# A change to a kernel

A Trainium2 kernel in raw Bass. Each change is traced through the code before it is run; then its result is given, and at the end why.

## The inputs

From the reference program:

~~~python
D_MODEL = 1024
BATCH = 1
SEQ = 512
DEPTH = 1
N_HEADS = 8
HEAD_DIM = 64
N_KV_GROUPS = 2
HEADS_PER_GROUP = N_HEADS // N_KV_GROUPS
ATTN_WIDTH = N_HEADS * HEAD_DIM
KV_WIDTH = N_KV_GROUPS * HEAD_DIM
CMP_BLOCK = 32
CMP_STRIDE = 16
CMP_HIDDEN = 128
SEL_BLOCK = 64
SEL_TOP = 16
WINDOW = 512
Q_CHUNK = 64
FORCE_BONUS = 1.0e4
NEG_INF = -1.0e30
CONV_CH = 512
CONV_WIDTH = 31
FFN_DIM = 2816
FFN_CONV_WIDTH = 3
NORM_EPS = 1e-6
IN_SIZES = (ATTN_WIDTH, KV_WIDTH, KV_WIDTH, KV_WIDTH, KV_WIDTH, KV_WIDTH, KV_WIDTH,
            3 * N_HEADS, 2 * CONV_CH, 2 * D_MODEL)
N_IN = sum(IN_SIZES)
DEPTH_2 = 2
GRID_W = 64
Q_BLOCK = 128
EPS = 1e-6
ROPE_THETA = 10000.0
A_HEADS = 8
A_KV_HEADS = 2
A_GROUPS = A_HEADS // A_KV_HEADS
A_Q = A_HEADS * HEAD_DIM
A_KV = A_KV_HEADS * HEAD_DIM
A_OUT = A_Q
B_HEADS = 8
B_NOPE = 64
B_ROPE = 32
B_V = 64
B_Q_LORA = 256
B_KV_LORA = 128
B_OUT = B_HEADS * B_V
C_HEADS = 16
C_KV_HEADS = 4
C_GROUPS = C_HEADS // C_KV_HEADS
WINDOW_2 = 128
def setup_inputs(seed=0):
    out = dict(first_inputs(seed))
    for name, value in second_inputs(seed + 1).items():
        if name != "x":
            out[name + "_2"] = value
    return out
def setup_inputs(seed=0):
    import zlib
    import numpy as np
    out = dict(_drawn_inputs(seed))
    spreads = {}
    factors = {'cmp_pe_k': 8.0,
     'cmp_pe_v': 2.926,
     'conv_dw_b': 3.756,
     'conv_ln_g': 2.813,
     'conv_ln_b': 7.92,
     'ffn_dw_b': 4.115,
     'norm_w_2': 8.0,
     'ada_b_2': 4.52,
     'a_q_norm_2': 8.0,
     'a_k_norm_2': 8.0,
     'b_q_lora_norm_2': 8.0,
     'b_kv_lora_norm_2': 8.0,
     'b_w_uq_2': 3.18,
     'b_w_uk_2': 3.374,
     'c_sink_2': 8.0,
     'final_norm_2': 2.842}
    for name, (base, spread) in spreads.items():
        noise = np.random.default_rng([zlib.crc32(name.encode()), seed]).standard_normal(out[name].shape)
        drawn = base * np.exp(spread * noise) if base else spread * noise
        out[name] = __import__('jax').numpy.asarray(drawn.astype(out[name].dtype))
    for name, factor in factors.items():
        out[name] = (out[name] * factor).astype(out[name].dtype)
    return out
~~~

## The kernel

This version passes the check below. Parts that the changes do not touch are left out, as marked.

~~~python
from contextlib import ExitStack
import numpy as np
import concourse.bass as bass
from concourse import mybir
F32 = mybir.dt.float32
F32R = mybir.dt.float32r
I32 = mybir.dt.int32
ACT = mybir.ActivationFunctionType
ALU = mybir.AluOpType
AX_X = mybir.AxisListType.X
P = 128
T = 512
TT = T // P
D = 1024
DC = D // P
EPS = 1e-6
NEG = -1.0e30
HEADS = 8
HD = 64
CMP_BLOCK, CMP_STRIDE = 32, 16
NCMP = (T - CMP_BLOCK) // CMP_STRIDE + 1
NCP = 32
TAPS = 31
CONV_CH = 512
CC = CONV_CH // P
# ... lines 26 to 31 left out
UNITS = (
# ... lines 33 to 50 left out
UNIT = {u: n for n, u in enumerate(UNITS)}
NU = len(UNITS)
WS = 5
# ... lines 54 to 66 left out
PREP_K = {12: 0, 13: 1, 20: 2, 24: 3}
PREP_Q = {11: 0, 13: 1, 21: 2, 25: 3}
PREP_R = {10: 0, 19: 1}
# ... lines 70 to 76 stand in the diff
def c_heads(p):
    a = p // 4 * 8 + p % 4
    return a, a + 4
def c_slope(h):
    return 2.0 ** (-8.0 * (h + 1) / C_HEADS)
def order_up(i):
    return i // 2 + (i % 2) * FC
RAW_BANKS, BIAS_BANK = (0, 1, 2), (3,)
# ... lines 85 to 90 stand in the diff
ADA_UP = 2 * FC - ADA_AT
def fa_first(i):
    return (i - 20) // 2 if 20 <= i < 36 and i % 2 == 0 else None
# ... lines 94 to 96 left out
class Signal:
    def __init__(self, sem, name, known, found):
        self.sem, self.name, self.known, self.found, self.n = sem, name, known, found, 0
    def up(self, key, by=1):
        self.n += by
        self.found[(self.name, key)] = self.n
        return self.sem, by
    def at(self, key):
        return self.sem, self.known.get((self.name, key), 1)
class Banks:
    def __init__(self, tiles, signals, known, found):
        self.tiles, self.signals, self.known, self.found = tiles, signals, known, found
        self.last, self.turn = {}, {}
    def take(self, pe, pool, key):
        n = self.turn.get(pool, 0)
        self.turn[pool] = n + 1
        b = pool[n % len(pool)]
        if b in self.last:
            name, step = self.known.get(("freed", self.last[b]), ("sq_ready", "x"))
            pe.wait_ge(*self.signals[name].at(step))
        self.last[b] = key
        self.found[("bank", key)] = b
        return self.tiles[b]
    def of(self, key):
        return self.tiles[self.known.get(("bank", key), 0)]
    def freed(self, key, signal, step):
        self.found[("freed", key)] = (signal.name, step)
LIN, SC, TR, OB = (0, 1), (2, 3), (4, 5), (6, 7)
WIDE = LIN + SC
H_BANKS = (6, 7)
UP, CACT = (0, 1, 2, 3, 6, 7), (4, 5)
Q_BANKS = (1, 2, 0, 3)
N_FILL, N_S, N_O = (0,), (1, 2), (3, 6)
EOUT_BANKS, EOUT_REST = (0, 1, 2), (3, 0, 1, 2)
AB_FILL_BANK, AB_S, AB_O = (0,), (1, 2), (3, 6)
C_FILL, C_S, C_T, C_O, C_R = (0, 3), (1, 2), (4, 5), (6,), (7,)
def program(nc, d, out, known):
    found = {}
    ctx = ExitStack()
    with ctx:
        def sb(name, cols, dt=F32):
            return ctx.enter_context(nc.sbuf_tensor(name, [P] + list(cols), dt))
# ... lines 139 to 142 left out
        bank = Banks([ctx.enter_context(nc.psum_tensor(f"bank{b}", [P, 512], F32)) for b in range(8)],
                     signals, known, found)
        with nc.sbuf_tensor("h_first", [P, 16 * T], F32) as h_use:
# ... lines 146 to 148 left out
        with nc.sbuf_tensor("first", [P, 16 * T], F32) as first_use:
# ... lines 150 to 157 left out
        whi = sb("whi", [WS, D], F32R)
        with nc.sbuf_tensor("raw", [P, WS, D], F32) as raw:
            pass
        wlo = sb("wlo", [WS, D], F32R)
# ... lines 162 to 164 left out
        nmax, rsum, rinv = sb("nmax", [192]), sb("rsum", [192]), sb("rinv", [192])
        XB, AB = DC * T, 18048
        xbuf = sb("xbuf", [XB])
        with nc.sbuf_tensor("arena", [P, AB], F32) as arena:
# ... lines 169 to 175 left out
        xT = xbuf[:].rearrange("p (c t) -> p c t", c=DC)
        place = [0]
        def area(n, at=None):
# ... lines 179 to 184 left out
        def col(name, i=0, n=1):
            return cols[:, COLS[name][0] + i:COLS[name][0] + i + n]
# ... lines 187 to 194 left out
        distc = area(TT * NCP)
# ... lines 196 to 202 left out
        cp = area(768).rearrange("p (s n) -> p s n", s=3)
# ... lines 204 to 226 left out
        spread2 = area(T)
# ... lines 228 to 237 left out
        eckv, ekr = area(T), area(T)
# ... lines 239 to 261 left out
        rsb = hs[:, 0, :]
        shr = sb("shr", [2, DC, 2], F32R)
        rawb = statf[:, 340:346]
# ... lines 265 to 286 left out
        landed = [signal(f"landed{r}") for r in range(WS)]
        w_hi = signal("w_hi")
        w_split = signal("w_split")
        unit_done = signal("unit_done")
        pe_did = signal("pe_did")
# ... lines 292 to 294 left out
        sq_ready = signal("sq_ready")
        act_did = signal("act_did")
# ... lines 297 to 300 left out
        dve_did = signal("dve_did")
        sm_ready = signal("sm_ready")
        pool_did = signal("pool_did")
        stored = signal("stored")
# ... lines 305 to 315 left out
        def ab_scale(p, half, qt, n=1):
# ... lines 317 to 319 left out
        def c_window(qt):
            k0 = max(qt - 1, 0)
            return k0, min(qt + 1, TT - 1) - k0 + 1
        def pt_cols(p, half, qt):
            k0, nk = c_window(qt)
# ... lines 325 to 328 left out
        def p3c(i, half, sink=0):
# ... lines 330 to 335 left out
        def _(pe):
            mm = nc.tensor.matmul
            def h_parts(k):
                return hhi[:, k, :], hlo[:, k, :]
            def y_parts(k):
                return yhi(k), ylo(k)
            def unit(name, i, src=h_parts, first=None, inline=True, pool=WIDE, extra=None):
                u = UNIT[(name, i)]
                s = u % WS
                state = {}
                def piece(k):
                    if k == 0:
                        pe.wait_ge(w_split.sem, u + 1)
                        state["b"] = bank.take(pe, pool, (name, i))
                    if first:
                        pe.wait_ge(*first(k))
                    b = state["b"]
                    hi, lo = src(k)
                    for part, (w, x) in enumerate(((whi, hi), (whi, lo), (wlo, hi))):
                        m = mm(b[:, :], w[:, s, k * P:(k + 1) * P], x,
                               start=(k == 0 and part == 0), stop=(k == DC - 1 and part == 2))
                    if extra:
                        m = extra(k, s)
                    if k == DC - 1:
                        m.then_inc(*unit_done.up(u))
                if inline:
                    for k in range(DC):
# ... lines 363 to 373 stand in the diff
                def first_extra(k, s):
                    if k == 4:
# ... lines 376 to 378 left out
                    return bias(tag, layer, 0, k, s)
# ... lines 380 to 392 left out
            def sums(name, c, n, src=None, ready=None, pool=TR):
                pe.wait_ge(*(ready(c) if ready else sq_ready.at((name, c))))
                if c == 0:
                    bank.take(pe, pool, (name, "sum"))
                b = bank.tiles[found[("bank", (name, "sum"))]]
# ... lines 398 to 405 left out
            def sums_part(name, b, part, at=0):
                if part == 0:
                    pe.wait_ge(*dve_did.at((name, "acc", DC - 2)))
                    src = sq_sum[name]
                else:
                    pe.wait_ge(*sq_ready.at((name, DC - 1)))
                    src = sqt[:, known.get(("sqslot", (name, DC - 1)), 0), :]
                for tt in range(TT):
                    m = mm(b[:, at + tt:at + tt + 1], src[:, tt * P:(tt + 1) * P], ones[:, 0:1],
                           start=(part == 0 and at + tt == 0), stop=(part == 1), skip_group_check=True)
                return m
            def sums_once(name, part=None, pool=TR):
                for x in (0, 1) if part is None else (part,):
                    b = bank.take(pe, pool, (name, "sum")) if x == 0 else bank.tiles[found[("bank", (name, "sum"))]]
                    m = sums_part(name, b, x)
                if x:
                    m.then_inc(*pe_did.up((name, "sum")))
            def spread(name, c0, pool=TR, at=0):
                pe.wait_ge(*dve_did.at((name, "stat")))
                b = bank.take(pe, pool, (name, "spread"))
                for tt in range(TT):
                    m = mm(b[:, tt * P:(tt + 1) * P], stat[:, c0, at + tt:at + tt + 1].to_broadcast([P, P]),
                           ident[:, :], start=True, stop=True)
                m.then_inc(*pe_did.up((name, "spread")))
            def norm(name, c0=0):
                stats(name, DC)
                spread(name, c0)
            def n_scores(s):
                i, b, qt = n_steps[s]
# ... lines 435 to 439 left out
                banks = [bank.take(pe, N_S, ("S", "N", s, half)) for half in range(2)]
# ... lines 441 to 460 left out
                b = bank.tiles[found[("bank", ("O", "N", s // TT))]]
# ... lines 462 to 477 left out
            def cmp_scores(qt):
# ... lines 479 to 486 left out
                m.then_inc(*s_done.up(("cmp", qt)))
            def cmp_turn(qt):
                pe.wait_ge(*dve_did.at(("cmp", "p", qt)))
# ... lines 490 to 492 left out
                m.then_inc(*pt_done.up(("cmp", qt)))
            def cmp_values(i):
                pe.wait_ge(*ptc.at(("cmp", TT - 1)))
# ... lines 496 to 511 left out
                b = bank.tiles[found[("bank", ("conv", i))]]
# ... lines 513 to 606 left out
            for i in range(2 * FC):
                part = unit("up", i, src=y_parts, first=(lambda k: dve_did.at(("n2lo", k))) if i == 0 else None,
                            inline=False, pool=UP)
# ... lines 610 to 624 left out
            def down_rows(i):
                pe.wait_ge(w_split.sem, UNIT[("down", i)] + 1)
                pe.wait_ge(*dve_did.at(("fa", i)))
            for part in (2, 3, 7), (6, 4, 5, 1, 0):
                for i in range(2):
# ... lines 630 to 636 left out
                    if n == 0:
                        m.then_inc(*unit_done.up(UNIT[("down", i)]))
            for i in range(2, LATE):
# ... lines 640 to 642 left out
                m.then_inc(*unit_done.up(UNIT[("down", i)]))
# ... lines 644 to 646 left out
                b = bank.tiles[found[("bank", ("fe", "sum"))]]
# ... lines 648 to 656 left out
            for n in range(DC):
                for i in range(LATE if n >= 2 else FC - 1, FC):
                    m = down_block(i, n)
                    if n == DC - 1:
                        m.then_inc(*unit_done.up(UNIT[("down", i)]))
                    elif i == FC - 1:
                        m.then_inc(*pe_did.up(("down", n)))
            def head_sums(c):
                pe.wait_ge(*sq_ready.at(("qk", c)))
                if c == 0:
                    bank.take(pe, TR, ("qk", "sum"))
                b = bank.tiles[found[("bank", ("qk", "sum"))]]
                for tt in range(TT):
                    m = mm(b[:, tt * 10 + 2 * c:tt * 10 + 2 * c + 2],
                           sqt[:, known.get(("sqslot", ("qk", c)), 0), tt * P:(tt + 1) * P], sel2[:, :],
                           start=(c == 0 and tt == 0), stop=(c == 4), skip_group_check=True)
                m.then_inc(*pe_did.up(("qk", "sum", c)))
            raw_units("e", 0, RAW_E, raw_e, double_sums, lambda: spread("e", 0, at=TT))
            unit("ekr", 0, first=lambda k: dve_did.at(("e", "h", k)), pool=TR)
            spread("f", 0)
            sums("cq", 0, 2)
            sums("cq", 1, 2)
            for c in range(5):
                unit(*(("eq", c) if c < 4 else ("ek", 0)), pool=E_BANKS)
                if c == 0:
# ... lines 682 to 684 left out
            unit("ev", 0, pool=E_BANKS)
# ... lines 686 to 739 left out
                b = bank.tiles[found[("bank", ("O", "AB", p))]]
# ... lines 741 to 761 left out
            def key_prep(j):
                b = bank.take(pe, C_R, ("KN", j))
                mm(b[:, :], uk[:, j * P:(j + 1) * P], eckv[:, :], start=True, stop=True).then_inc(*pe_did.up(("KN", j)))
# ... lines 765 to 775 left out
            eout = {}
            for i in range(n + 4):
# ... lines 778 to 798 left out
                for j, k0, k1 in EOUT_FIRST.get(i, ()):
                    if k0 == 0:
                        eout[j] = unit("eout", j, src=e_parts, first=lambda k: dve_did.at(("ey", k)), inline=False,
                                       pool=EOUT_BANKS)
                    for k in range(k0, k1):
                        eout[j](k)
            for j in range(len(eout)):
                eout[j](DC - 1)
            for i in range(len(eout), DC):
                unit("eout", i, src=e_parts, pool=EOUT_REST)
            raw_units("o", 1, RAW_O, raw_o, lambda part: sums_once("o", part), lambda: spread("o", 0))
            for i in range(len(RAW_O), DC):
                unit("oq", i, first=(lambda k: dve_did.at(("o", "h", k))) if i == len(RAW_O) else None,
                     pool=TR if i == len(RAW_O) else O_BANKS)
            for i in range(2):
                unit("ok", i, pool=O_BANKS)
            for i in range(2):
                unit("ov", i, pool=O_BANKS)
            turn_unit("ov", 0, otmp[:, 0, :])
            unit("og", 0, pool=C_FILL[1:])
            turn_unit("ov", 1, otmp[:, 1, :])
            def c_scores(i):
                p, qt = c_steps[i]
                k0, nk = c_window(qt)
                banks = [bank.take(pe, C_S, ("S", i, half)) for half in range(2)]
# ... lines 824 to 838 left out
            def c_values(i):
# ... lines 840 to 849 left out
                for kt in (qt - 1,) if qt < TT - 1 else (qt - 1, qt):
                    q0 = max(kt - 1, 0)
                    nq = min(kt + 1, TT - 1) - q0 + 1
                    for half in range(2):
                        g = p // 4 * 2 + half
                        m = mm(b[64 * half:64 * half + 64, q0 * P:(q0 + nq) * P], ov[:, kt, g * HD:(g + 1) * HD],
                               pt_c(p, half, kt, q0 - kt + 1, nq), start=(kt == 0), stop=(kt == TT - 1),
                               skip_group_check=True)
# ... lines 858 to 863 stand in the diff
                    c_scores(i)
                if i < n - TT:
                    part = unit("og", i // TT + 1, inline=False, pool=C_FILL) if i % TT == 0 else part
                    for k in range(3 * (i % TT), min(3 * (i % TT) + 3, DC)):
                        part(k)
                if 2 <= i < n + 2:
# ... lines 870 to 877 stand in the diff
        def _(pool):
            g = nc.gpsimd
            g.memset(ident[:, :], 0.0).then_inc(*pool_did.up("ident0"))
            g.memset(ones[:, :], 1.0).then_inc(*pool_did.up("ones"))
            g.memset(sel2[:, :], 0.0).then_inc(*pool_did.up("sel0"))
            pool.wait_ge(*pool_did.at("sel0"))
            g.memset(sel2[0:64, 0:1], 1.0).then_inc(*pool_did.up("sel1"))
            g.memset(sel2[64:128, 1:2], 1.0).then_inc(*pool_did.up("sel2"))
# ... lines 886 to 899 stand in the diff
                    split(u // WS, u % WS)
                if end // WS > turn:
                    with pool.Fori(turn, end // WS, 1) as at:
                        for s in range(WS):
                            split(at, s)
                for u in range(max(end // WS * WS, first), end):
                    split(u // WS, u % WS)
            def split_part(u, part):
                s = u % WS
                if part == 0:
                    pool.wait_ge(landed[s].sem, u // WS * 16 + 16)
# ... lines 911 to 919 stand in the diff
                p, qt = c_steps[i]
                pool.wait_ge(*dve_did.at(("C", "rinv", i)))
# ... lines 922 to 924 left out
                        .then_inc(*p_norm.up(("C", i, half)))
            def c_sink(i):
# ... lines 927 to 934 stand in the diff
            for i in range(len(c_steps)):
                c_norm(i)
                if i + 3 < len(c_steps):
                    c_sink(i + 3)
# ... lines 939 to 944 stand in the diff
            def load(turn, s, wait):
                if wait:
                    sp.wait_ge(unit_done.sem, turn * WS + (s + 1 - WS))
                u = turn * WS + s
                src = d["w"][bass.ds(u, 1)] if wait else d["w"][u:u + 1]
                sp.dma_start(raw[:, s, :], src.rearrange("a p n -> (a p) n")).then_inc(landed[s].sem, 16)
            load(0, 0, False)
            for c in range(0, DC, 2):
                sp.dma_start(xT[:, c, :], d["xT"][c]).then_inc(*xload[c].up(0, 16))
            load(0, 1, False)
            sp.dma_start(cols[:, DC:], d["cols"][:, DC:]).then_inc(*loaded.up("cols", 16))
            for s in range(2, WS):
                load(0, s, False)
            with sp.Fori(1, NU // WS, 1) as turn:
                for s in range(WS):
# ... lines 960 to 969 stand in the diff
            sqn = [0]
            def square(name, c, src, ready, scale=1.0):
# ... lines 972 to 984 left out
                A(sqt[:, s, :], src, ACT.Square, scale=scale).then_inc(*sq_ready.up((name, c)))
# ... lines 986 to 993 left out
            def raw_high(tag, c, src, gain, ready):
                act.wait_ge(*ready)
                A(src(c)[0], xT[:, c, :], ACT.Copy, scale=gain).then_inc(*act_did.up((tag, "rhi", c)))
            def rms_copy(tag):
                act.wait_ge(*pe_did.at((tag, "spread")))
                A(rsb, bank.of((tag, "spread"))[:, :], ACT.Copy).then_inc(*act_did.up((tag, "rsb")))
            def raw_add(unit_, x):
                act.wait_ge(*dve_did.at((*unit_, "scaled")))
                b = bank.of(unit_)[:, :]
                A(b, b, ACT.Identity, bias=rawb[:, x:x + 1]).then_inc(*act_did.up((*unit_, "added")))
                act.wait_ge(*act_did.at((*unit_, "added")))
            def h_high(name, first=0, n=DC, shift=None):
                for c in range(first, n):
                    act.wait_ge(*dve_did.at((name, "hs", c)))
                    if shift is None:
                        A(hhi[:, c, :], h_bank(c), ACT.Copy).then_inc(*act_did.up((name, "hhi", c)))
# ... lines 1010 to 1012 left out
            for c in range(1, DC, 2):
                act.dma_start(xT[:, c, :], d["xT"][c]).then_inc(*xload[c].up(0, 16))
# ... lines 1015 to 1017 left out
            for c in range(DC):
# ... lines 1019 to 1022 left out
                if c == 0:
                    A(bank.tiles[ACC_BANK][:, :], xT[:, c, :], ACT.Square).then_inc(*act_did.up(("n1", "sq0")))
# ... lines 1025 to 1029 left out
            act.dma_start(distc, d["distc"]).then_inc(*tables_load.up("dist", 16))
# ... lines 1031 to 1060 left out
            for i in range(4):
                if i == 2:
                    act.wait_ge(*dve_did.at("cubic"))
                    A(gel[:, 0, 256:256 + 4 * NCP], gel[:, 0, 128:128 + 4 * NCP], ACT.Tanh,
                      scale=0.7978845608028654).then_inc(*act_did.up("gelu"))
# ... lines 1066 to 1182 left out
            def ffn_conv(i):
# ... lines 1184 to 1186 left out
                A(ua[:, i % 4, :], bank.of(("up", i))[:, :], ACT.Identity,
                  scale=col("ffw", order_up(i) * 3 + 2), bias=col("ffb", order_up(i)))\
# ... lines 1189 to 1276 left out
            A(qkr[:, 8, :], ek, ACT.Copy).then_inc(*act_did.up("ekhi"))
            gate_tanh("ega", 1)
            gate_tanh("ega", 2)
            def ab_exp(s):
                p, qt = ab_steps[s]
                for half in range(2):
                    x = n_col(p, half, qt)
                    act.wait_ge(*sm_ready.at(("AB", s)))
                    A(abp[:, s % 3, half, :], abp[:, s % 3, half, :], ACT.Exp, bias=nmax[:, x:x + 1],
                      scale=ab_scale(p, half, qt), accum_out=rsum[:, x:x + 1]).then_inc(*p_ready.up(("AB", s, half)))
# ... lines 1287 to 1294 left out
            def prep_copy(name, i, dst, rows):
                act.wait_ge(*pe_did.at((name, i)))
                A(dst, bank.of((name, i))[0:rows, :], ACT.Copy).then_inc(*act_did.up((name, i)))
                bank.freed((name, i), act_did, (name, i))
            def prep_high(name, j, to):
# ... lines 1300 to 1302 left out
                A(to[j % 2][0], bank.of((name, j))[:, :], ACT.Copy).then_inc(*act_did.up((name, j)))
            n = len(ab_steps)
            for i in range(n + 7):
# ... lines 1306 to 1318 left out
                if i - 3 in PREP_R:
                    j = PREP_R[i - 3]
                    act.wait_ge(*dve_did.at(("QR", j, "rope")))
                    A(QR[j][0], QRraw[j], ACT.Copy).then_inc(*act_did.up(("QR", j, "hi")))
                if i == KEY_ROPE + 3:
                    act.wait_ge(*dve_did.at(("KR", "rope")))
                    A(KR[0], ekr[:, :], ACT.Copy).then_inc(*act_did.up(("KR", "hi")))
                if i % 2 and i < 2 * len(AB_FILL):
                    gate_tanh(*AB_FILL[i // 2])
                if i >= 8 and (i - 8) % TT == 0:
                    p = (i - 8) // TT
                    act.wait_ge(*dve_did.at(("AB", "y", p)))
                    A(yhi(p) if p < 4 else qkr[:, p - 4, :], sqt[:, p % 2, :], ACT.Copy, scale=0.5)\
                        .then_inc(*act_did.up(("AB", "yhi", p)))
# ... lines 1333 to 1338 stand in the diff
            act.dma_start(distC, d["distC"]).then_inc(*tabload.up("distC", 16))
            for i in range(DC):
                if i < len(RAW_O):
                    raw_add(RAW_O[i], 3 + i)
                evac("oq", i, yhi(i), scale=col("qsc", i))
# ... lines 1344 to 1352 left out
            def og_evac(i):
                act.wait_ge(*unit_done.at(UNIT[("og", i)]))
                if i >= 3:
                    act.wait_ge(*dve_did.at(("C", "y", i - 3)))
                A(osg[:, i % 3, :], bank.of(("og", i))[:, :], ACT.Tanh, scale=0.5).then_inc(*act_did.up(("og", i)))
            def c_exp(i):
                p, qt = c_steps[i]
                for half in range(2):
                    x = c_col(p, half, qt)
                    act.wait_ge(*sm_ready.at(("C", i, half)))
                    act.wait_ge(*pool_did.at(("C", "sink", i)))
                    A(p3c(i, half, 1), p3c(i, half, 1), ACT.Exp, bias=nmax[:, x:x + 1],
                      scale=-1.0, accum_out=rsum[:, x:x + 1]).then_inc(*p_ready.up(("C", i, half)))
            def c_copy(i):
                p, qt = c_steps[i]
                k0, nk = c_window(qt)
# ... lines 1369 to 1376 left out
            for i in range(n + 5):
# ... lines 1378 to 1383 left out
                if i >= 8 and (i - 8) % TT == 0:
                    p = (i - 8) // TT
                    act.wait_ge(*dve_did.at(("C", "y", p)))
# ... lines 1387 to 1393 stand in the diff
            def link(ins):
                ins.then_inc(*dve_did.up(("link", dve_did.n)))
                dve.wait_ge(dve_did.sem, dve_did.n)
# ... lines 1397 to 1400 left out
            def inverse_root(y, b, n, key=None):
                v, t = b[:, 128:128 + n], b[:, 192:192 + n]
                if key in ROOTS:
                    V.reciprocal(t, v).then_inc(*dve_did.up((key, "square")))
                    dve.wait_ge(*act_did.at((key, "root")))
# ... lines 1406 to 1417 left out
            def add_square(name, c):
                x = sqt[:, known.get(("sqslot", (name, c)), 0), :]
                dve.wait_ge(*sq_ready.at((name, c)))
# ... lines 1421 to 1425 left out
            def raw_low(tag, c, src, gain):
                hi, lo = src(c)
                dve.wait_ge(*act_did.at((tag, "rhi", c)))
                V.scalar_tensor_tensor(lo, xT[:, c, :], gain, hi.bitcast(F32), ALU.mult, ALU.subtract)\
# ... lines 1430 to 1437 stand in the diff
            def h_split(name, src, gain, shift=None, first=0, n=DC + 1):
                dve.wait_ge(*pe_did.at((name, "spread")))
                b = bank.of((name, "spread"))
                for c in range(first, n):
                    if c < DC:
                        if c >= 2:
                            dve.wait_ge(*dve_did.at((name, "h", c - 2)))
                        V.scalar_tensor_tensor(h_bank(c), src(c), gain(c), b[:, :], ALU.mult, ALU.mult)\
# ... lines 1446 to 1448 left out
                    if c >= 1:
                        k = c - 1
                        dve.wait_ge(*act_did.at((name, "hhi", k)))
                        if shift is None:
                            V.tensor_tensor(hlo[:, k, :], h_bank(k), hhi[:, k, :].bitcast(F32),
                                            ALU.subtract).then_inc(*dve_did.up((name, "h", k)))
# ... lines 1455 to 1458 left out
            def raw_split(tag, units, x, gain, shift):
                src = lambda c: xT[:, c, :]
# ... lines 1461 to 1476 left out
            for c in range(DC):
# ... lines 1478 to 1481 left out
                if c and c < DC - 1:
                    acc = bank.tiles[ACC_BANK][:, :]
                    dve.wait_ge(*act_did.at(("n1", "sq0")))
                    dve.wait_ge(*sq_ready.at(("n1", c)))
# ... lines 1486 to 1494 left out
            def conv_scale(i):
                dve.wait_ge(*unit_done.at(UNIT[("conv", i)]))
                dve.wait_ge(*act_did.at(("n1", "rsb")))
# ... lines 1498 to 1506 left out
            TAPS_FIRST = (1, 1, 4, 1)
            steps = [(k, c) for c in range(CC) for k in range(TAPS - 1, TAPS - 1 - TAPS_FIRST[c], -1)]
# ... lines 1509 to 1518 left out
            def taps(n):
                for k, c in steps[:n]:
                    tap(k, c)
                del steps[:n]
# ... lines 1523 to 1626 left out
            def n_max(s):
# ... lines 1628 to 1630 left out
                for half in range(2):
# ... lines 1632 to 1634 left out
                    V.tensor_tensor_reduce(np_[:, s % 3, half, 0:L], bank.of(("S", "N", s, half))[:, 0:L],
                                           dist[:, T - L:T], -n_slope(i + 4 * half), 3.0e38, ALU.add, ALU.min,
                                           nmax[:, x:x + 1]).then_inc(*sm_ready.up(("N", s, half)))
# ... lines 1638 to 1655 left out
            def n_add_cmp(i):
                dve.wait_ge(*act_did.at(("cmp", "o", i)))
                V.tensor_tensor(nacc(i), nacc(i), ncmp(i), ALU.add).then_inc(*dve_did.up(("N", "o", i)))
            def o_low(i):
                dve.wait_ge(*act_did.at(("ohi", i)))
# ... lines 1661 to 1677 stand in the diff
                r = rinv[:, x:x + 8]
                dve.wait_ge(*p_ready.at(("cmp", qt)))
                link(V.tensor_reduce(rsum[:, x:x + 8], c3, AX_X, ALU.add))
# ... lines 1681 to 1685 left out
                V.tensor_tensor(c3, c3, r.unsqueeze(2).to_broadcast([P, HEADS, NCP]), ALU.mult)\
                    .then_inc(*dve_did.up(("cmp", "p", qt)))
# ... lines 1688 to 1711 left out
            def low_z(c):
                dve.wait_ge(*act_did.at(("zhi", c)))
                V.scalar_tensor_tensor(ylo(4 + c), cacc[:, c, :], 0.5, yhi(4 + c).bitcast(F32),
                                       ALU.mult, ALU.subtract).then_inc(*dve_did.up(("y", 4 + c)))
            n = len(n_steps)
            for i in range(n + 7):
# ... lines 1718 to 1725 left out
                if i >= 7 and (i - 7) % TT == 0 and i < n + 7:
                    n_out((i - 7) // TT)
                if i + 1 in N_HIGH:
# ... lines 1729 to 1736 stand in the diff
            var_rstd()
            for c in range(CC):
                scale_z(c)
# ... lines 1740 to 1743 left out
            def merged_low(i):
                dve.wait_ge(*act_did.at(("mhi", i)))
                V.scalar_tensor_tensor(hlo[:, i, :], merged[:, i, :], 0.5, hhi[:, i, :].bitcast(F32),
                                       ALU.mult, ALU.subtract).then_inc(*dve_did.up(("m", i)))
            for i in range(DC):
                dve.wait_ge(*unit_done.at(UNIT[("y", i)]))
# ... lines 1750 to 1763 left out
            for i in range(DC):
                dve.wait_ge(*unit_done.at(UNIT[("wout", i)]))
# ... lines 1766 to 1772 left out
                V.scalar_tensor_tensor(ylo(i), xT[:, i, :], col("n2g", i), yhi(i).bitcast(F32),
                                       ALU.mult, ALU.subtract).then_inc(*dve_did.up(("n2lo", i)))
# ... lines 1775 to 1792 left out
            def fa_low(i):
                dve.wait_ge(*act_did.at(("fhi", i)))
                V.scalar_tensor_tensor(hlo[:, i % DC, :], fa[:, i, :], 0.5, hhi[:, i % DC, :].bitcast(F32),
                                       ALU.mult, ALU.subtract).then_inc(*dve_did.up(("fa", i)))
            def ffn_scale(i):
                dve.wait_ge(*unit_done.at(UNIT[("up", i)]))
# ... lines 1799 to 1801 left out
                V.tensor_tensor(b[:, :], b[:, :], spread2, ALU.mult).then_inc(*dve_did.up(("un", i)))
# ... lines 1803 to 1818 left out
            dve.wait_ge(*act_did.at("spread2"))
# ... lines 1820 to 1848 left out
            for i in range(DC):
                if i < DC - 1:
                    dve.wait_ge(*pe_did.at(("down", i)))
                else:
                    dve.wait_ge(*unit_done.at(UNIT[("down", FC - 1)]))
# ... lines 1854 to 1860 left out
            raw_low("e", DC - 1, raw_e, fgn[:, DC - 1:DC])
            def norm_in_place(name, gain, key):
# ... lines 1863 to 1869 stand in the diff
            dve.wait_ge(*pe_did.at(("fe", "sum")))
            b = bank.of(("fe", "sum"))
            v, w = b[:, 128:128 + 2 * TT], stat[:, 2, 0:TT]
            link(V.tensor_scalar(v[:, 0:TT], b[:, 0:TT], 1.0 / D, EPS, ALU.mult, ALU.add))
            link(V.tensor_scalar(w, v[:, 0:TT], EPS * D, None, ALU.mult))
            link(V.tensor_tensor(w, b[:, TT:2 * TT], w, ALU.add))
            link(V.tensor_scalar(v[:, TT:2 * TT], w, 1.0 / D, None, ALU.mult))
# ... lines 1877 to 1927 left out
            V.tensor_tensor(qkr[:, 9, :], ek, qkr[:, 8, :].bitcast(F32), ALU.subtract).then_inc(*dve_did.up("eklo"))
# ... lines 1929 to 1939 left out
                    link(V.tensor_tensor_reduce(abp[:, s % 3, half, :], bank.of(("S", "AB", s, half))[:, :], zero, 1.0,
                                                -3.0e38, ALU.add, ALU.max, nmax[:, x + half:x + half + 1]))
# ... lines 1942 to 2043 left out
            def c_max(i):
                p, qt = c_steps[i]
                k0, nk = c_window(qt)
# ... lines 2047 to 2052 left out
                    V.tensor_tensor_reduce(p3c(i, half), bank.of(("S", i, half))[:, 0:nk * P],
                                           distC[:, j0:j0 + nk * P], -c_slope(h), nsink[:, h:h + 1],
                                           ALU.add, ALU.min, nmax[:, x:x + 1])\
# ... lines 2056 to 2100 left out
def kernel(**inputs):
# ... lines 2102 to 2106 left out
        return np.concatenate(blocks, axis=1)
    w_in = a["w_in"][0]
    at = np.cumsum([0, 512, 128, 128, 128, 128, 128, 128, 24, 1024, 2048])
    col = lambda w, start, n=P: w[:, start:start + n]
    pair = lambda w, start, h0, h1: cat(col(w, start + h0 * HD, HD), col(w, start + h1 * HD, HD))
    up, down = a["ffn_w_up"][0], a["ffn_w_down"][0]
# ... lines 2113 to 2179 left out
    end = np.arange(NCP)[None, None, :] * CMP_STRIDE + CMP_BLOCK - 1
    distc = np.where((t >= end) & (np.arange(NCP) < NCMP)[None, None, :], end - t, NEG)\
# ... lines 2182 to 2188 left out
    half = np.arange(P)[:, None] % 32
# ... lines 2190 to 2218 left out
~~~

## The check

Each version is built for the chip and then run in the instruction-level simulator with its race detector on. The run must end, and the outputs must be finite and agree with the reference within bounds. A version can fail by a data race, a semaphore race, a deadlock, NaN or inf, wrong values, a read of memory that it has not written, or a refusal by the build. The simulator fills memory that was never written with NaN and refuses most reads of bytes that still belong to an earlier tile. The race detector takes semaphore waits and drains, with what follows from them, as order. Queue order serves between TensorE's matmuls and transposes, except in the row-tile case below; on another engine it does not order a compute instruction's write after an earlier compute instruction's read, whatever the distance. It also counts as data races, when nothing orders them, two engines on one PSUM bank and 32-partition quadrant, reads included; two matmuls from different row tiles of one tiling mode into one bank and quadrant; and two Pool instructions in which different Q7 cores both read or both write the same 16 partitions, the cores being counted from each operand's start partition. A wait on an engine's compute instruction covers its earlier compute instructions. Most reads of SBUF or PSUM bytes last written under another tensor's name are refused, padding included.

## Change 1, to the kernel above

~~~diff
--- before.py
+++ after.py
@@ -70,7 +70,12 @@
 KEY_ROPE = 1
 AB_FILL = [("ega", 3), ("egb", 0), ("egb", 1), ("egb", 2), ("egb", 3)]
 EOUT_FIRST = {32: ((0, 0, 3),), 33: ((0, 3, 6),), 34: ((1, 0, 7), (0, 6, 7)), 35: ((2, 0, 7),)}
-TAPS_LIGHT = 12
+OOUT_FIRST = {28: ((0, 0, 2),), 29: ((0, 2, 4),), 30: ((0, 4, 6),), 31: ((1, 0, 3),), 32: ((1, 3, 6),), 33: ((2, 0, 3),),
+              34: ((2, 3, 6), (0, 6, 7)), 35: ((1, 6, 7), (2, 6, 7))}
+OOUT_BANKS, OOUT_REST = (0, 3, 7), (1, 2, 0, 3)
+Z_POOL = (0, 1, 2)
+Z_STORE = (3, 4, 0, 5, 1, 6, 7, 2)
+TAPS_AT = (1, 1, 1, 1, 4, 1, 3, 1, 2, 1, 3, 2, 3, 3, 3, 2, 3, 2, 3, 1, 3, 2, 3, 2, 3, 3, 3, 1, 3, 2, 3, 2, 2, 2)
 CMP_S, CMP_TURN, CMP_O, N_HIGH = (1, 3, 5, 7), (5, 7, 9, 11), (13, 15, 16, 17), (18, 20, 28, 36)
 def n_slope(h):
     return 2.0 ** -(h + 1)
@@ -85,6 +90,7 @@
 CONV_BANKS, XG_BANKS, ACC_BANK, CONV_FIRST = (0, 1, 2, 3, 4), (5, 6), 7, 4
 E_BANKS = (3, 0, 1, 2)
 O_BANKS = (3, 0, 1, 2, 3, 0, 1, 2)
+ACT_HIGH = (("eout", 5), ("eout", 6), ("eout", 7))
 RAW_E, RAW_O = (("ecq", 0), ("ecq", 1), ("eckv", 0)), (("oq", 0), ("oq", 1), ("oq", 2))
 ROOTS = ("n1", "fe", "o", "z")
 ADA_AT = 4
@@ -363,11 +369,11 @@
                         piece(k)
                 return piece
             def bias(tag, layer, j, k, s):
-                if k == 0:
-                    bank.take(pe, BIAS_BANK, (tag, "bias", j))
+                if k == 0 and j == 0:
+                    bank.take(pe, BIAS_BANK, (tag, "bias"))
                 b = bank.tiles[BIAS_BANK[0]]
                 for w in (whi, wlo):
-                    m = mm(b[:, 0:2], w[:, s, k * P:(k + 1) * P], shr[:, layer, k, :],
+                    m = mm(b[:, 2 * j:2 * j + 2], w[:, s, k * P:(k + 1) * P], shr[:, layer, k, :],
                            start=(k == 0 and w is whi), stop=(k == DC - 1 and w is wlo), skip_group_check=True)
                 return m
             def raw_units(tag, layer, units, src, sums_, spread_):
@@ -858,6 +864,7 @@
                 if qt == TT - 1:
                     m.then_inc(*pv_done.up(("C", p)))
             n = len(c_steps)
+            oout = {}
             pe.wait_ge(*dve_did.at(("oklo", 1)))
             for i in range(n + 4):
                 if i < n:
@@ -870,8 +877,16 @@
                     c_turn(i - 2)
                 if 3 <= i < n + 3:
                     c_values(i - 3)
-            for i in range(DC):
-                unit("oout", i, src=y_parts, first=(lambda k: dve_did.at(("oy", k))) if i == 0 else None)
+                for j, k0, k1 in OOUT_FIRST.get(i, ()):
+                    if k0 == 0:
+                        oout[j] = unit("oout", j, src=y_parts, first=lambda k: dve_did.at(("oy", k)), inline=False,
+                                       pool=OOUT_BANKS)
+                    for k in range(k0, k1):
+                        oout[j](k)
+            for j in range(len(oout)):
+                oout[j](DC - 1)
+            for i in range(len(oout), DC):
+                unit("oout", i, src=y_parts, pool=OOUT_REST)
             sums_once("z")
             spread("z", 0)
         @block.gpsimd
@@ -886,14 +901,17 @@
             pool.wait_ge(*pool_did.at("sel2"))
             g.affine_select(out=ident[:, :], in_=ident[:, :], compare_op=ALU.not_equal, fill=1.0, base=0,
                             pattern=[[-1, P]], channel_multiplier=1).then_inc(*pool_did.up("const"))
+            def low_half(s, half):
+                at = slice(half * D // 2, (half + 1) * D // 2)
+                return g.tensor_tensor(wlo[:, s, at], raw[:, s, at], whi[:, s, at].bitcast(F32), ALU.subtract)
             def split(turn, s):
                 pool.wait_ge(landed[s].sem, turn * 16 + 16)
                 g.tensor_tensor(whi[:, s, 0:2], raw[:, s, 0:2], ones[:, :], ALU.mult)
                 g.tensor_scalar(whi[:, s, 2:D], raw[:, s, 2:D], 1.0, 1.0, ALU.mult, ALU.mult)\
                     .then_inc(w_hi.sem, 1)
                 pool.wait_ge(w_hi.sem, turn * WS + (s + 1))
-                g.tensor_tensor(wlo[:, s, :], raw[:, s, :], whi[:, s, :].bitcast(F32), ALU.subtract)\
-                    .then_inc(w_split.sem, 1)
+                low_half(s, 0)
+                low_half(s, 1).then_inc(w_split.sem, 1)
             def splits(first, end):
                 turn = -(-first // WS)
                 for u in range(first, min(turn * WS, end)):
@@ -911,9 +929,8 @@
                     g.tensor_tensor(whi[:, s, 0:2], raw[:, s, 0:2], ones[:, :], ALU.mult)
                     g.tensor_scalar(whi[:, s, 2:D], raw[:, s, 2:D], 1.0, 1.0, ALU.mult, ALU.mult).then_inc(w_hi.sem, 1)
                     return
-                at = slice((part - 1) * D // 2, part * D // 2)
                 pool.wait_ge(w_hi.sem, u + 1)
-                m = g.tensor_tensor(wlo[:, s, at], raw[:, s, at], whi[:, s, at].bitcast(F32), ALU.subtract)
+                m = low_half(s, part - 1)
                 if part == 2:
                     m.then_inc(w_split.sem, 1)
             def c_norm(i):
@@ -927,8 +944,14 @@
                 a, b = c_heads(c_steps[i][0])
                 g.tensor_copy(p3[:, i % 3, :, 3 * P:3 * P + 1], nsink[:, a:b + 1:4].unsqueeze(2))\
                     .then_inc(*pool_did.up(("C", "sink", i)))
+            splits(0, UNIT[ACT_HIGH[0]])
+            for unit_ in ACT_HIGH:
+                u = UNIT[unit_]
+                pool.wait_ge(w_hi.sem, u + 1)
+                low_half(u % WS, 0)
+                low_half(u % WS, 1).then_inc(w_split.sem, 1)
             end = UNIT[("og", 0)] + WS
-            splits(0, end)
+            splits(UNIT[ACT_HIGH[-1]] + 1, end)
             pool.wait_ge(*dve_did.at("nsink"))
             for i in range(3):
                 c_sink(i)
@@ -939,6 +962,9 @@
                 if i % TT:
                     split_part(end + i // TT, i % TT - 1)
             splits(end + len(c_steps) // TT, NU)
+            pool.wait_ge(*act_did.at(("z", "rsb")))
+            for c in Z_POOL:
+                g.tensor_tensor(xT[:, c, :], xT[:, c, :], rsb, ALU.mult).then_inc(*pool_did.up(("res", c)))
         @block.sync
         def _(sp):
             sp.dma_start(cols[:, 0:DC], d["cols"][:, 0:DC]).then_inc(*n1g_load.up("n1g", 16))
@@ -960,10 +986,10 @@
                     load(turn, s, True)
             for s in range(NU % WS):
                 load(NU // WS, s, True)
-            for i in range(DC):
-                sp.wait_ge(*dve_did.at(("res", i)))
+            for i in Z_STORE:
+                sp.wait_ge(*(pool_did if i in Z_POOL else dve_did).at(("res", i)))
                 sp.dma_start(out[i], xT[:, i, :]).then_inc(*stored.up(i, 16))
-            sp.wait_ge(*stored.at(DC - 1))
+            sp.wait_ge(*stored.at(Z_STORE[-1]))
         @block.scalar
         def _(act):
             A = nc.scalar.activation
@@ -1333,6 +1359,12 @@
             for i in range(DC):
                 raw_high("o", i, raw_o, gn[:, 1, i:i + 1], dve_did.at(("x3", i)))
                 square("o", i, xT[:, i, :], None)
+                if i == 2:
+                    for unit_ in ACT_HIGH:
+                        u = UNIT[unit_]
+                        act.wait_ge(landed[u % WS].sem, u // WS * 16 + 16)
+                        act.wait_ge(w_hi.sem, u)
+                        A(whi[:, u % WS, :], raw[:, u % WS, :], ACT.Copy).then_inc(w_hi.sem, 1)
             root("o")
             rms_copy("o")
             o_shift = lambda c: modc[:, 1, c:c + 1]
@@ -1387,7 +1419,12 @@
                     A(yhi(p), otmp[:, p % 2, :], ACT.Copy, scale=0.5).then_inc(*act_did.up(("C", "yhi", p)))
             for i in range(DC):
                 square("z", i, xT[:, i, :], dve_did.at(("x4", i)))
+                if i in Z_POOL:
+                    act.wait_ge(*sq_ready.at(("z", i)))
+                    A(xT[:, i, :], xT[:, i, :], ACT.Copy, scale=col("fn", i)).then_inc(*act_did.up(("z", "gain", i)))
             root("z")
+            act.wait_ge(*pe_did.at(("z", "spread")))
+            A(rsb, bank.of(("z", "spread"))[:, :], ACT.Copy).then_inc(*act_did.up(("z", "rsb")))
         @block.vector
         def _(dve):
             V = nc.vector
@@ -1430,8 +1467,9 @@
                     .then_inc(*dve_did.up((tag, "rlo", c)))
             def raw_scale(tag, unit_, j, x):
                 dve.wait_ge(*unit_done.at(UNIT[unit_]))
-                link(V.tensor_reduce(rawb[:, x:x + 1], bank.of((tag, "bias", j))[:, 0:2], AX_X, ALU.add))
-                bank.freed((tag, "bias", j), dve_did, ("link", dve_did.n - 1))
+                link(V.tensor_reduce(rawb[:, x:x + 1], bank.of((tag, "bias"))[:, 2 * j:2 * j + 2], AX_X, ALU.add))
+                if j == len(RAW_E) - 1:
+                    bank.freed((tag, "bias"), dve_did, ("link", dve_did.n - 1))
                 dve.wait_ge(*act_did.at((tag, "rsb")))
                 b = bank.of(unit_)[:, :]
                 V.tensor_tensor(b, b, rsb, ALU.mult).then_inc(*dve_did.up((*unit_, "scaled")))
@@ -1661,17 +1699,18 @@
                 V.tensor_tensor(ylo(i), nacc(i), yhi(i).bitcast(F32), ALU.subtract).then_inc(*dve_did.up(("y", i)))
             def cmp_max(qt):
                 x = 128 + qt * 8
-                S, c3 = bank.of(("S", "cmp", qt)), cp[:, qt % 3, :].rearrange("p (h n) -> p h n", h=HEADS)
+                S = bank.of(("S", "cmp", qt))[:, 0:256].rearrange("p (h n) -> p h n", h=HEADS)
+                c3 = cp[:, qt % 3, :].rearrange("p (h n) -> p h n", h=HEADS)
                 dve.wait_ge(*s_done.at(("cmp", qt)))
+                link(V.tensor_tensor(S, S, distc[:, qt * NCP:(qt + 1) * NCP].unsqueeze(1).to_broadcast([P, HEADS, NCP]),
+                                     ALU.add))
+                link(V.tensor_reduce(nmax[:, x:x + 8], S, AX_X, ALU.max))
+                link(V.tensor_tensor(S, S, nmax[:, x:x + 8].unsqueeze(2).to_broadcast([P, HEADS, NCP]), ALU.subtract))
                 if qt >= 3:
                     dve.wait_ge(*pt_done.at(("cmp", qt - 3)))
-                link(V.tensor_tensor(c3, S[:, 0:256].rearrange("p (h n) -> p h n", h=HEADS),
-                                     distc[:, qt * NCP:(qt + 1) * NCP].unsqueeze(1).to_broadcast([P, HEADS, NCP]), ALU.add))
-                bank.freed(("S", "cmp", qt), dve_did, ("link", dve_did.n - 1))
-                link(V.tensor_reduce(nmax[:, x:x + 8], c3, AX_X, ALU.max))
-                link(V.tensor_tensor(c3, c3, nmax[:, x:x + 8].unsqueeze(2).to_broadcast([P, HEADS, NCP]), ALU.subtract))
-                V.tensor_tensor(c3, c3, col("slope8", 0, HEADS).unsqueeze(2).to_broadcast([P, HEADS, NCP]), ALU.mult)\
+                V.tensor_tensor(c3, S, col("slope8", 0, HEADS).unsqueeze(2).to_broadcast([P, HEADS, NCP]), ALU.mult)\
                     .then_inc(*sm_ready.up(("cmp", qt)))
+                bank.freed(("S", "cmp", qt), sm_ready, ("cmp", qt))
             def cmp_norm(qt):
                 x = 128 + qt * 8
                 c3 = cp[:, qt % 3, :].rearrange("p (h n) -> p h n", h=HEADS)
@@ -1729,8 +1768,8 @@
                     n_add_cmp(N_HIGH.index(i + 1))
                 if i - 1 in N_HIGH:
                     o_low(N_HIGH.index(i - 1))
-                if i < n:
-                    taps(1 if i < TAPS_LIGHT else -(-len(steps) // (n - i)))
+                if i <= len(TAPS_AT):
+                    taps(TAPS_AT[i] if i < len(TAPS_AT) else len(steps))
             neg_mean()
             for c in range(CC):
                 center(c)
@@ -1863,7 +1902,7 @@
                 dve.wait_ge(*pe_did.at((name, "sum")))
                 rstd(name, 0, 1.0 / D)
                 dve.wait_ge(*pe_did.at((name, "spread")))
-                for c in range(DC):
+                for c in range(len(Z_POOL), DC):
                     V.scalar_tensor_tensor(xT[:, c, :], xT[:, c, :], gain(c), bank.of((name, "spread"))[:, :],
                                            ALU.mult, ALU.mult).then_inc(*dve_did.up((key, c)))
                 bank.freed((name, "spread"), dve_did, (key, DC - 1))
~~~

### Trace

**Step 1. The hunks in order.**
- Constants: `TAPS_LIGHT` goes. `OOUT_FIRST`, `OOUT_BANKS` (0, 3, 7), `OOUT_REST` (1, 2, 0, 3), `Z_POOL`, `Z_STORE`, `TAPS_AT` and `ACT_HIGH` arrive.
- `bias`: one take of bank 3 per tag, columns 2j to 2j+1 for unit j.
- PE tail of C: three `oout` units are issued piecewise from step 28, and the rest use `OOUT_REST`.
- Pool: `low_half` writes `wlo` in two halves. For `eout` 5 to 7 Pool skips `whi`. It later multiplies xT chunks 0 to 2 by `rsb`.
- SP: stores follow `Z_STORE`, waiting on `pool_did` or `dve_did`.
- ACT: writes `whi` for three units with `w_hi` increments, applies the z gain to chunks 0 to 2, and copies the z spread to `rsb`.
- DVE: `raw_scale` reads bias columns 2j and frees once; `cmp_max` works in PSUM; taps follow the new table; `norm_in_place` covers chunks 3 to 7.

**Step 2. Piece counts of `oout`.** Unit 0 gets k 0-1, 2-3, 4-5, then 6. Unit 1 gets 0-2 at step 31, 3-5 at 32, 6 at 35. Unit 2 gets 0-2 at 33, 3-5 at 34, 6 at 35. The loop after it issues k = 7 for 0, 1, 2 in that order, so `unit_done` rises in unit order. Piece 6 at step 34 needs `oy` 6, whose high half ACT makes at i = 32 (8 + 4·6). No piece is missed or repeated.

**Step 3. Banks of `oout`.** Units 0, 1, 2 take 0, 3, 7. With `C_FILL` (0, 3), og1, 3, 5 and 7 use bank 0, so `oout` 0 at step 28 waits for og7's release. Could that hang? `og_evac(7)` waits for `("C", "y", 4)`, about step 24, but the loop line that calls it is left out, so its step is unknown. Units 3 to 7 take 1, 2, 0, 3, 1, and the two reuses of banks 0 and 3 wait for the evacuations of `oout` 0 and 1, which have finished by then.

**Step 4. `w_hi` shared by two engines.** Let u be `eout` 5. Pool's `splits(0, u)` raises `w_hi` to exactly u. ACT waits for u, writes, and increments to u+1. For the next unit it waits for u+1, its own increment. Pool cannot increment again until it has waited for u+3 in the third trip. Can different increments meet a wait? None is concurrent, so no. The overwritten `whi` slot is free: `landed` at `u // WS * 16 + 16` follows the load, which waited for `unit_done` ≥ u-4, hence unit u-5's matmuls. Pool reads `whi` after `pool.wait_ge(w_hi.sem, u + 1)`.

**Step 5. `low_half`.** The two Pool halves touch disjoint columns, and each partition stays with the same core. The increment sits on the second, and a wait on it covers the first.

**Step 6. Bias in one bank.** `bias` for j = 1 no longer takes the bank, so PE's write to columns 2:4 has lost the wait for the j = 0 reduce. On DVE, `raw_scale` for j = 0 waits for `unit_done` of unit 0, then reads `bank.of((tag, "bias"))[:, 0:2]`. Does anything keep that read from PE's unit 1 bias matmuls in bank 3, all quadrants? In the old code PE's j = 1 take waited for that very reduce, so the unchanged DVE code before it cannot wait for unit 1's bias without a deadlock. In the other direction, `spread` waits for `stat`, and `raw_scale` has its `rsb` wait after the reduce, so `stat` comes before the reduce and does not cover it. Parts of `raw_units` and `raw_split` are left out, but no printed line orders the two. The Trainium skill's page "PSUM — Partial Sum Buffer" states that a TensorE write and a VectorE read collide on one bank and quadrant even at disjoint columns. The accumulation itself survives: the second `start` clears only bits, and the j = 0 data is finished.

**Step 7. `cmp_max`.** S is in PSUM and each op has one PSUM tensor input; `distc`, `nmax` and `slope8` are in SBUF. Output is fp32. Links chain the in-place ops. The wait for `pt_done` of qt-3 still precedes the first write of `c3`. `bank.freed` now names `sm_ready`, the last read of S. This is in order.

**Step 8. Taps.** The first list is 4·31 - 7 = 117 taps. `TAPS_AT` has 34 entries summing to 75, and at i = 34 `taps(len(steps))` drains the remaining 42. The loop reaches 38, so every tap runs before `neg_mean`.

**Step 9. z gain and z multiply.** For c in 0 to 2, ACT waits for its own square, then scales xT in place. Pool waits for `("z", "rsb")`, a later ACT instruction, which covers the gains. Each chunk is then multiplied in SBUF, legal for Pool. SP waits on `pool_did` for 0, 1 and 2, and on `dve_did` for the rest. Final storage is chunk 2, whose semaphore is the last waited for.

**Step 10. The z spread bank.** PE's `spread("z", 0)` ends with an increment of `("z", "spread")`. ACT then does
`act.wait_ge(*pe_did.at(("z", "spread")))` and `A(rsb, bank.of(("z", "spread"))[:, :], ACT.Copy)`.
DVE in `norm_in_place` does `dve.wait_ge(*pe_did.at((name, "spread")))` and at once, for c = 3, reads `bank.of((name, "spread"))[:, :]` in `scalar_tensor_tensor`, then again for 4 to 7. Is there an order between them? DVE has no wait on `("z", "rsb")`, and ACT has none on `("res", c)`. The whole body of `norm_in_place` from the `rstd` call to the release is printed. Both are released by the same PE increment and read all 128 partitions of the same bank. The same PSUM page counts a ScalarE read with a VectorE read as a collision, and the check includes reads. In the old code only DVE read this bank after the spread.

**Step 11. Weighing.** Two unordered pairs on a PSUM bank stand: the bias bank (met earlier, in the e layer, resting partly on left-out lines) and the z spread bank (fully printed, present on every schedule). The possible hang of step 3 rests on an unseen line and ranks below. The values themselves look consistent. The forecast is a data race through a PSUM bank conflict.

Verdict before the run: it fails with a data race (chance of passing: 4 in 100).

### Result

The version failed with a data race.

~~~text
PsumBankConflict: PSUM bank conflict (core 0): DVE READ(bank3) and the earlier PE WRITE(bank3) both use PSUM bank 3, partitions 0-31, and nothing orders them: the earlier instruction is PE instruction #3653 and engine DVE is only synchronized with PE instructions through #3643.
Prior Instruction I-4332 :  PE Matmult out=[dt.float32@bank3_set+2:[[512, 128], [1, 2]]] in=[dt.float32r@shr_set+2:[[32, 128], [1, 2]], dt.float32r@wlo_set+3200:[[5120, 128], [1, 128]]] start_tensor_calc=False stop_tensor_calc=False tile_size=(128, 128) tile_position=(0, 0) 
Current Instruction I-11732 : DVE TensorReduce wait:S[unit_done]>=118 out=[dt.float32@stat_set+340:[[384, 128], [1, 1]]] in=[dt.float32@bank3_set:[[512, 128], [1, 2]]] op=AluOpType.add axis=AxisListType.X  update:S[dve_did]++1
  Fi
~~~

## Trying a fix

Step 6 found it. The PE write at column +2 of bank 3 is unit 1's bias matmul, k = 1; the DVE TensorReduce, released by unit_done >= 118, is unit 0's. The reduce must follow all three units. Step 10's unordered pair on the z spread bank needs an order too.

~~~diff
--- before.py
+++ after.py
@@ -1467,5 +1467,5 @@
                     .then_inc(*dve_did.up((tag, "rlo", c)))
             def raw_scale(tag, unit_, j, x):
-                dve.wait_ge(*unit_done.at(UNIT[unit_]))
+                dve.wait_ge(*unit_done.at(UNIT[(RAW_E if tag == "e" else RAW_O)[-1]]))
                 link(V.tensor_reduce(rawb[:, x:x + 1], bank.of((tag, "bias"))[:, 2 * j:2 * j + 2], AX_X, ALU.add))
                 if j == len(RAW_E) - 1:
@@ -1902,5 +1902,5 @@
                 dve.wait_ge(*pe_did.at((name, "sum")))
                 rstd(name, 0, 1.0 / D)
-                dve.wait_ge(*pe_did.at((name, "spread")))
+                dve.wait_ge(*act_did.at((name, "rsb")))
                 for c in range(len(Z_POOL), DC):
                     V.scalar_tensor_tensor(xT[:, c, :], xT[:, c, :], gain(c), bank.of((name, "spread"))[:, :],
~~~

The last unit's increment follows every bias matmul, so no reduce meets a PE write, and bank 3 is still taken once. The three units likely need nothing from raw_scale, having banks 0, 1 and 2; left-out lines could hide a cycle. The wait on the rsb copy puts DVE after ACT's read and, through it, after the spread. The release of og7's bank and left-out C lines remain a risk, but passing is likelier than not. Chance of passing: 80 in 100.

The patched version passed the check.

The pass confirms that the two waits together satisfy the check; the second was never tested alone, and the patched version was not run on a chip. The patch cures both pairs: all bias matmuls finish before the first reduce, and DVE reads the z spread after ACT. It gives up overlap of the early reduces and scalings with later raw units. A take per unit in `bias`, with its release, was another place. That the units need nothing from `raw_scale` was a guess.

## Why change 1 failed

The deciding rule stands in the check and in the Trainium skill's PSUM page: two engines on one bank and quadrant with nothing ordering them can collide, disjoint columns included. Before the change, unit 1's take waited for the release recorded after unit 0's reduce. That page reports wrong read data and status 1004 for a TensorE write against a VectorE read, so a chip can be harmed when the two overlap in time (not run).

The trace in hindsight. Step 6 decided it: the lost take on bank 3, in the e layer, as reported.

Three places rest on guesses. Step 3's "Units 3 to 7 take 1, 2, 0, 3, 1" assumes a fresh turn, but `turn` is keyed by the tuple and `Q_BANKS` equals `OOUT_REST`; its uses are left out. Step 3's "which have finished by then" is unshown: the take waits for them. Step 8's 117 and 42, and its last step 38, rest on left-out lines; the printed list holds 7 taps, while 34 entries summing to 75 recounts correctly.

Step 10's ACT and DVE reads of the z spread bank were a second real conflict by the printed lines, not named in the message. The patched version orders them by the wait on `act_did`, and no run tested that pair alone. Step 3's hang did not occur: the patched version leaves the `oout` lines as they were, and its run ended.

To carry over. When several groups are packed into disjoint columns of one PSUM bank and the per-group take is dropped, list which reader's wait each dropped take carried, and check the next group's TensorE writes against the earlier group's read by bank and quadrant.
